# A change to a kernel

A Trainium2 kernel in raw Bass. Each change is traced through the code before it is run; then its result is given, and at the end why.

## The inputs

From the reference program:

~~~python
D_MODEL = 1024
BATCH = 1
SEQ = 512
DEPTH = 1
DEC_BATCH = 8
DEC_SEQ = 16
PAST_LEN = 1024
CHUNK = 64
GM_CHUNK = 128
GM_HEADS = 8
GM_HEAD_DIM = 128
GM_WIDTH = GM_HEADS * GM_HEAD_DIM
SSD_HEADS = 16
SSD_HEAD_DIM = 64
SSD_WIDTH = SSD_HEADS * SSD_HEAD_DIM
SSD_GROUPS = 2
SSD_STATE = 128
CONV_W = 4
CONV_DIM = SSD_WIDTH + 2 * SSD_GROUPS * SSD_STATE
D_MIX = GM_WIDTH + SSD_WIDTH
D_IN_PROJ = 2 * GM_WIDTH + SSD_WIDTH + CONV_DIM + SSD_HEADS
D_FF = 2816
N_MOD = 9
EPS = 1e-6
kernel_name = "hymba_gmlp_ssd_macaron_adaln_stream"
_drawn_inputs = setup_inputs
def setup_inputs(seed: int = 0) -> dict:
    key = jax.random.key(seed)
    ks = jax.random.split(key, 25)
    f32 = jnp.float32
    def nrm(k, shape, s):
        return jax.random.normal(k, shape, f32) * s
    dt0 = jnp.exp(jax.random.uniform(ks[17], (DEPTH, SSD_HEADS), f32, math.log(1e-3), math.log(1e-1)))
    return {
        "x_prompt": nrm(ks[0], (BATCH, SEQ, D_MODEL), 1.0),
        "x_sample": nrm(ks[1], (DEC_BATCH, DEC_SEQ, D_MODEL), 1.0),
        "state_ssm": nrm(ks[2], (DEPTH, DEC_BATCH, SSD_HEADS, SSD_HEAD_DIM, SSD_STATE), 0.1),
        "state_conv": nrm(ks[3], (DEPTH, DEC_BATCH, CONV_W - 1, CONV_DIM), 0.5),
        "c_prompt": nrm(ks[4], (BATCH, D_MODEL), 1.0),
        "c_sample": nrm(ks[5], (DEC_BATCH, D_MODEL), 1.0),
        "w_ada": nrm(ks[6], (DEPTH, D_MODEL, N_MOD * D_MODEL), 0.5 * D_MODEL ** -0.5),
        "b_ada": nrm(ks[7], (DEPTH, N_MOD * D_MODEL), 0.02),
        "norm_g": 1.0 + nrm(ks[8], (DEPTH, 3, D_MODEL), 0.02),
        "ffn_w1": nrm(ks[9], (DEPTH, 2, D_MODEL, 2 * D_FF), D_MODEL ** -0.5),
        "ffn_w2": nrm(ks[10], (DEPTH, 2, D_FF, D_MODEL), D_FF ** -0.5),
        "w_in": nrm(ks[11], (DEPTH, D_MODEL, D_IN_PROJ), D_MODEL ** -0.5),
        "gm_norm_g": 1.0 + nrm(ks[12], (DEPTH, GM_WIDTH), 0.02),
        "gm_ws": nrm(ks[13], (DEPTH, GM_HEADS, GM_CHUNK, GM_CHUNK), GM_CHUNK ** -0.5),
        "gm_b": 1.0 + nrm(ks[14], (DEPTH, GM_HEADS, GM_CHUNK), 0.02),
        "conv_w": nrm(ks[15], (DEPTH, CONV_W, CONV_DIM), CONV_W ** -0.5),
        "conv_b": nrm(ks[16], (DEPTH, CONV_DIM), 0.02),
        "dt_bias": dt0 + jnp.log(-jnp.expm1(-dt0)),
        "a_log": jnp.log(jax.random.uniform(ks[18], (DEPTH, SSD_HEADS), f32, 1.0, 16.0)),
        "d_skip": 1.0 + nrm(ks[19], (DEPTH, SSD_HEADS), 0.1),
        "ssd_norm_g": 1.0 + nrm(ks[20], (DEPTH, SSD_WIDTH), 0.02),
        "w_out": nrm(ks[21], (DEPTH, D_MIX, D_MODEL), D_MIX ** -0.5),
        "final_norm_g": 1.0 + nrm(ks[22], (D_MODEL,), 0.02),
        "w_ada_final": nrm(ks[23], (D_MODEL, 2 * D_MODEL), 0.5 * D_MODEL ** -0.5),
        "b_ada_final": nrm(ks[24], (2 * D_MODEL,), 0.02),
    }
def setup_inputs(seed=0):
    import zlib
    import numpy as np
    out = dict(_drawn_inputs(seed))
    spreads = {}
    factors = {'gm_norm_g': 8.398,
     'gm_b': 46.035,
     'd_skip': 5.295,
     'ssd_norm_g': 32.939,
     'final_norm_g': 2.875,
     'b_ada_final': 2.833}
    for name, (base, spread) in spreads.items():
        noise = np.random.default_rng([zlib.crc32(name.encode()), seed]).standard_normal(out[name].shape)
        drawn = base * np.exp(spread * noise) if base else spread * noise
        out[name] = __import__('jax').numpy.asarray(drawn.astype(out[name].dtype))
    for name, factor in factors.items():
        out[name] = (out[name] * factor).astype(out[name].dtype)
    return out
~~~

## The kernel

This version passes the check below. Parts that the changes do not touch are left out, as marked.

~~~python
from contextlib import ExitStack
import concourse.bass as bass
from concourse import mybir
F32 = mybir.dt.float32
F32R = mybir.dt.float32r
ACT = mybir.ActivationFunctionType
ALU = mybir.AluOpType
AX = mybir.AxisListType
P = 128
D_MODEL = 1024
SEQ = 512
DEC_BATCH = 8
DEC_SEQ = 16
TOK = SEQ + DEC_BATCH * DEC_SEQ
HALF = TOK // 2
BANK = 512
TT = TOK // P
ST = TT - 1
KD = D_MODEL // P
NSTR = 1 + DEC_BATCH
GRP = TOK // DEC_SEQ
D_FF = 2816
FF_TILES = D_FF // P
PARTS = (KD, KD, FF_TILES - 2 * KD)
# ... lines 25 to 31 left out
CONV_DIM = D_MODEL + 2 * SSD_G * NSTATE
CT = CONV_DIM // P
# ... lines 34 to 39 left out
MODT = (N_MOD + 2) * KD
# ... lines 41 to 51 left out
ADA_COLS = 2 * P
ADA_FIRST = 2 * D_MODEL // ADA_COLS
ADA_RING = 4
# ... lines 55 to 63 stand in the diff
                  y_prompt, y_sample, ssm_prompt, conv_prompt, ssm_sample, conv_sample, gm_v_sample):
    top = ExitStack()
    def sb(name, shape, dt=F32, stack=None):
        return (stack or top).enter_context(nc.sbuf_tensor(name, shape, dt))
    def ps(name, cols):
        return top.enter_context(nc.psum_tensor(name, [P, cols], F32))
    def sem(name):
        return top.enter_context(nc.semaphore(name))
    xT = sb("xT", [P, KD * TOK])
    hn_hi = sb("hn_hi", [P, KD * TOK], F32R)
    hn_lo = sb("hn_lo", [P, KD * TOK], F32R)
# ... lines 75 to 77 left out
    modc = sb("modc", [P, MODT, NSTR])
    gate = sb("gate", [P, 3, KD * GRP])
    par = sb("par", [P, N_PAR])
    ident = sb("ident", [P, P])
# ... lines 82 to 84 left out
    after = sb("after", [P, 2, P])
# ... lines 86 to 95 left out
    b_col = sb("b_col", [P, MODT])
    c_f32 = sb("c_f32", [P, KD, QUAD])
    quadsum = sb("quadsum", [P, NSTR])
    vecs = sb("vecs", [P, 3, HEADS])
    reg = ExitStack()
# ... lines 101 to 106 left out
    x_row = [sb(f"x_row{i}", [P, D_MODEL], stack=reg) for i in range(TT)]
    reg.close()
    reg = ExitStack()
    hid_hi = sb("hid_hi", [P, KD * TOK], F32R, reg)
# ... lines 111 to 117 stand in the diff
    ytm = sb("ytm", [P, TT * D_MODEL], stack=reg)
    sub = ExitStack()
# ... lines 120 to 127 left out
    conv_mem = ExitStack()
    tails = sb("tails", [P, CT, TAIL], stack=conv_mem)
# ... lines 130 to 136 stand in the diff
    h0s = [sb(f"h0s{i}", [P, DEC_BATCH, NSTATE], stack=sub) for i in range(H0_RING)]
    h0T = sb("h0T", [P, DEC_BATCH, P], stack=sub)
# ... lines 139 to 157 left out
    reg = ExitStack()
# ... lines 159 to 162 left out
    pB = ps("pB", 2 * BANK)
# ... lines 164 to 169 left out
    c_silu = sem("c_silu")
    c_tr, c_used, quads_done = sem("c_tr"), sem("c_used"), sem("quads_done")
# ... lines 172 to 178 stand in the diff
    w_in_sb = [sem(f"w_in_sb{i}") for i in range(2)]
    whi_done, wlo_done = sem("whi_done"), sem("wlo_done")
    unit_done = sem("unit_done")
# ... lines 182 to 190 left out
    nhi_ready, hn_ready = sem("nhi_ready"), sem("hn_ready")
    st_in, st_tr, st_done = sem("st_in"), sem("st_tr"), sem("st_done")
    dt_tr, dt_z_ready, dt_e_ready = sem("dt_tr"), sem("dt_z_ready"), sem("dt_e_ready")
    pad0_ready = sem("pad0_ready")
# ... lines 195 to 226 left out
    def kxn(w, k, n):
        return w[:, 0:k * n].rearrange("p (k n) -> p k n", n=n)
# ... lines 229 to 235 left out
    def by_group(ap3):
        return ap3.rearrange("p h (g t) -> p h g t", t=DEC_SEQ)
# ... lines 238 to 243 stand in the diff
    hout = [rT[:, 0:BANK], ssum[:, 0:BANK]]
    bblk = btm[:, 0:ST, :].rearrange("p c n -> p (c n)")
# ... lines 246 to 250 left out
    wout = w_out[0].rearrange("(k p) n -> p k n", p=P)
    wada = w_ada[0].rearrange("(k p) n -> p k n", p=P)
    wadaf = w_ada_final.rearrange("(k p) n -> p k n", p=P)
# ... lines 254 to 258 left out
    U_F0 = 0
    U_DT = ffn_units
# ... lines 261 to 263 left out
    U_OG = U_V + 2 * KD
    U_OY = U_OG + KD
    U_F1 = U_OY + KD
    U_END = U_F1 + ffn_units
    acc_h0, acc_h1 = acc[U_V % 2], acc[(U_V + 1) % 2]
    def unit_tiles(n, i=0):
        n += 2 * i if isinstance(i, int) else 0
        for base in (U_F0, U_F1):
            for kh in PARTS:
                base += 2 * kh
                if base <= n < base + KD:
                    return kh
                base += KD
# ... lines 277 to 286 stand in the diff
        def done(self, ins):
            ins.then_inc(self.s, 1)
            self.n += 1
            v = self.n if self.i is None else self.i * self.per + (self.n - self.start * self.per)
            self.eng.wait_ge(self.s, v)
    def repeat(eng, steps, per, start, stop, body):
        if stop - start == 1:
            body(start)
            return
        with eng.Fori(start, stop) as i:
            n0 = steps.n if steps else 0
            if steps:
                steps.i, steps.start, steps.per = i, start, per
            body(i)
            if steps:
                assert steps.n - n0 == per, (steps.n - n0, per)
                steps.n = n0 + per * (stop - start)
# ... lines 304 to 314 stand in the diff
        eng.wait_ge(acc_free[p], (n + 1 - p) // 2)
    LAST_SQUARE = {1: 0, 3: 1, 4: 2}
    ADDED0 = (0, KD, 2 * KD - 1, 3 * KD - 1, 4 * KD - 2)
    def wait(eng, s, v):
        if not isinstance(v, int) or v > 0:
            eng.wait_ge(s, v)
    block = top.enter_context(nc.Block())
    @block.sync
    def _(sp):
        def first_col(col):
            return col if isinstance(col, int) else sp.snap(col)
        def load_unit(n, i, rows, col):
            col = first_col(col)
# ... lines 328 to 364 stand in the diff
                    load_unit(n + d, i, src, i * (2 * P) + (col + d * P))
            return two
        def load_first(m):
            sp.dma_start(kxn(ada_raw[m % ADA_RING], KD, ADA_COLS),
                         wada[:, :, m * ADA_COLS:(m + 1) * ADA_COLS]).then_inc(ada_in[m % ADA_RING], 16)
        sp.dma_start(c_row[0:1, :], c_prompt).then_inc(setup_in, 16)
        sp.dma_start(c_row[1:NSTR, :], c_sample).then_inc(setup_in, 16)
        sp.dma_start(b_row[0:N_MOD * KD, :], b_ada[0].rearrange("(r c) -> r c", c=P)).then_inc(setup_in, 16)
        sp.dma_start(b_row[N_MOD * KD:MODT, :], b_ada_final.rearrange("(r c) -> r c", c=P)).then_inc(setup_in, 16)
        for r, src in ((R_NORM, norm_g[0].rearrange("a (r c) -> (a r) c", c=P)),
# ... lines 375 to 378 left out
            sp.dma_start(p_row[r:r + src.shape[0], :], src).then_inc(setup_in, 16)
        for q, src in enumerate((dt_bias, a_log, d_skip)):
            sp.dma_start(vecs[:, q, :], src[0].partition_broadcast(P)).then_inc(vecs_in, 16)
        for c in range(TT):
            src = x_prompt[0, c * P:(c + 1) * P, :] if c < ST else x_sample.rearrange("b t d -> (b t) d")
            sp.dma_start(x_row[c][:, :], src).then_inc(x_in[c], 16)
        for m in range(ADA_RING):
            load_first(m)
        for m in range(ADA_RING, ADA_FIRST):
            sp.wait_ge(ch_mm, m + 1 - ADA_RING)
# ... lines 389 to 391 left out
        sp.wait_ge(ch_tr, ADA_FIRST)
        sp.wait_ge(xt_tr, TT)
        sp.dma_start(st_row[:, :], state_conv[0].rearrange("b k c -> (b k) c")).then_inc(st_in, 16)
# ... lines 395 to 404 left out
        for d, col in ((0, COL_V), (1, COL_U)):
# ... lines 406 to 417 left out
        def vu(i):
            load_unit(U_V + 2, i, win, i * P + (COL_V + P))
# ... lines 420 to 426 stand in the diff
            cols = slice(f * P, (f + 1) * P)
            sp.dma_start(y_prompt[0].rearrange("(c p) d -> p c d", p=P)[:, :, cols],
                         y_row[:, 0:ST, cols]).then_inc(y_out, 16)
            sp.dma_start(y_sample.rearrange("b t d -> (b t) d")[:, cols], y_row[:, ST, cols]).then_inc(y_out, 16)
        sp.wait_ge(y_out, 2 * 16 * KD)
    @block.gpsimd
    def _(pool):
        st = Steps(pool, pool_step)
        def select(t, pattern, mult, base):
            st.done(nc.gpsimd.affine_select(out=t, in_=t, pattern=pattern, compare_op=ALU.is_ge, fill=0.0,
                                            base=base, channel_multiplier=mult))
        st.done(nc.gpsimd.memset(ident[:, :], 0.0))
        st.done(nc.gpsimd.affine_select(out=ident[:, :], in_=ident[:, :], pattern=[[-1, P]],
                                        compare_op=ALU.not_equal, fill=1.0, base=0, channel_multiplier=1))
# ... lines 441 to 455 left out
        def norm_samples(m, used0, shift, scale):
            pool.wait_ge(rms_mm, m + 1)
            if m != 4:
                nc.gpsimd.memset(ssum[:, :], 0.0).then_inc(ssum_zero, 1)
            pool.wait_ge(mod_ready, (1, 2, 2, 2, 3)[m])
            for f in range(KD):
                t = tms[f % 2]
                if f >= 2:
                    used0(f - 2)
                tv = by_stream(t[:, :])
                per_stream = [modc[:, q + f, 1:NSTR].unsqueeze(2).broadcast_to([P, DEC_BATCH, DEC_SEQ])
                              for q in (scale, shift)]
                st.done(nc.gpsimd.tensor_tensor(out=tv, in0=by_stream(xT[:, f * TOK + SEQ:(f + 1) * TOK]),
                                                in1=per_stream[0], op=ALU.mult))
                if f == 0:
                    pool.wait_ge(rs_ready, m + 1)
                st.done(nc.gpsimd.tensor_tensor(out=t[:, :], in0=t[:, :], in1=rT[:, SEQ:TOK], op=ALU.mult))
                nc.gpsimd.tensor_tensor(out=tv, in0=tv, in1=per_stream[1], op=ALU.add).then_inc(tms_ready, 1)
        norm_samples(0, lambda f: pool.wait_ge(hn_ready, f + 1), 0, KD)
        pool.wait_ge(unit_done, U_DT)
        for i in range(2):
            nc.gpsimd.memset(xpad[i][:, 0:CONV_W - 1], 0.0).then_inc(pad0_ready, 1)
        norm_samples(1, lambda f: pool.wait_ge(hn_ready, KD + f + 1), 3 * KD, 4 * KD)
        pool.wait_ge(tail_done, 1)
        pool.dma_start(conv_prompt[0, 0], tail_row[0:CONV_W - 1, :]).then_inc(tail_out, 16)
        pool.dma_start(conv_sample[0].rearrange("b k c -> (b k) c"), tail_row[CONV_W - 1:TAIL, :]).then_inc(tail_out, 16)
        for q in range(2):
# ... lines 483 to 494 left out
        norm_samples(3, lambda f: pool.wait_ge(hn_ready, 2 * KD + f + 1), 6 * KD, 7 * KD)
        norm_samples(4, lambda f: pool.wait_ge(of_ready, f + 1), 9 * KD, 10 * KD)
    @block.tensor
    def _(pe):
        mm = nc.tensor.matmul
        def unit(n, i, hi, lo, k_ready, ks=None):
            p, kt = n % 2, unit_tiles(n, i)
            wh, wl = kxn(whi[p], kt, P), kxn(wlo[p], kt, P)
            ks = range(kt) if ks is None else ks
            if ks[0] == 0:
                pe.wait_ge(wlo_done, i * 2 + (n + 1))
                wait(pe, acc_free[p], i + n // 2)
            for k in ks:
                k_ready(k)
                for t, (w, a) in enumerate(((wh, hi), (wh, lo), (wl, hi))):
                    for h in range(2):
                        last = mm(acc[p][:, h * BANK:h * BANK + HALF], w[:, k, :],
                                  a[:, k * TOK + h * HALF:k * TOK + (h + 1) * HALF],
                                  start=(k == 0 and t == 0), stop=(k == kt - 1 and t == 2))
            if ks[-1] == kt - 1:
                last.then_inc(unit_done, 1)
        def unit_by_halves(n, i, hi, lo, k_ready):
# ... lines 517 to 519 left out
            wait(pe, acc_free[p], i + n // 2)
# ... lines 521 to 534 left out
        def hn_wait(m):
            return lambda k: pe.wait_ge(hn_ready, m * KD + k + 1)
        def mean_square(m):
            out = acc[0] if m == 0 else pC
            j = LAST_SQUARE.get(m)
            pe.wait_ge(sq_added, ADDED0[m] + KD - (j is not None))
# ... lines 541 to 558 left out
        def to_tokens(out, src, used, v):
            wait(pe, used, v)
# ... lines 561 to 572 left out
        for c in range(TT):
            pe.wait_ge(x_in[c], 16)
            wait(pe, xt_done, c - 1)
            for f in range(KD):
                last = nc.tensor.transpose(acc[c % 2][:, f * P:(f + 1) * P], x_row[c][:, f * P:(f + 1) * P],
                                           ident[:, :])
# ... lines 579 to 595 stand in the diff
                last = mm(ch_cols[bank][:, f * NSTR:(f + 1) * NSTR], row[:, f * P:(f + 1) * P], quadsum[:, :],
                          start=True, stop=True)
            last.then_inc(ch_tr, 1)
# ... lines 599 to 601 left out
        for m in range(ADA_FIRST + 1):
            if m == ADA_FIRST:
                mean_square(0)
            if m < ADA_FIRST:
                wait(pe, ch_row, m - 1)
                first_rows(m)
            if m:
# ... lines 609 to 664 stand in the diff
        def x_pair(i):
            if after_first(i):
                unit(U_X, i, hn_hi, hn_lo, lambda k: None)
# ... lines 668 to 684 left out
        pe.wait_ge(conv_done, CT)
# ... lines 686 to 691 left out
        pe.wait_ge(xcv_ready, CT)
# ... lines 693 to 803 left out
        def mix(h):
            pe.wait_ge(vn_ready, h + 1)
            wait(pe, mix_used, h)
# ... lines 807 to 810 left out
        def vu(i):
# ... lines 812 to 814 left out
            to_tokens(pB, tmp[0], vc_ready, i).then_inc(vt_tr, 1)
# ... lines 816 to 823 left out
        to_tokens(pB, tmp[0], vc_ready, 0).then_inc(vt_tr, 1)
        vu(1)
        repeat(pe, None, 0, 2, KD, vu)
        for d in range(2):
            unit(U_OG + d, 0, gm_hi, gm_lo, lambda k: pe.wait_ge(gm_ready, KD - 1), ks=range(KD - 1))
# ... lines 829 to 840 left out
        def oy(i):
            for d in range(2):
                unit(U_OY + d, i, hn_hi, hn_lo, lambda k: pe.wait_ge(yfm_split, k + 1))
        repeat(pe, None, 0, 0, KD // 2 - 1, oy)
        unit(U_OY + KD - 2, 0, hn_hi, hn_lo, lambda k: None)
# ... lines 846 to 851 stand in the diff
        for f in range(KD):
# ... lines 853 to 857 left out
    def _(act):
        st = Steps(act, act_step)
        A = nc.scalar.activation
        def hi(n, i=0):
# ... lines 862 to 865 left out
            wait(act, unit_done, i * 2 + (n - 1))
            A(whi[p][:, 0:w], wraw[p][:, 0:w], ACT.Copy).then_inc(whi_done, 1)
        def done(n, i=0):
            act.wait_ge(unit_done, i * 2 + (n + 1))
# ... lines 870 to 872 left out
        def copy_r(m):
            act.wait_ge(r_tr, 2 * m + 1)
            A(rT[:, SEQ:TOK], pC[:, SEQ:TOK], ACT.Copy).then_inc(rs_ready, 1)
            act.wait_ge(r_tr, 2 * m + 2)
            A(rT[:, 0:SEQ], pC[:, 0:SEQ], ACT.Copy).then_inc(rinv_ready, 1)
# ... lines 878 to 884 left out
        def norm(m, hn0, shift, dst=None):
            for f in range(KD):
                b = modc[:, shift + f, 0:1]
                if dst is None:
# ... lines 889 to 891 left out
                    A(hn_hi[:, f * TOK + SEQ:(f + 1) * TOK], tms[f % 2][:, :], ACT.Copy).then_inc(nhi_ready, 1)
                else:
                    act.wait_ge(prod_ready, prod0[0] + f + 1)
                    wait(act, of_tr, f - 1)
                    A(dst[f % 2][:, 0:SEQ], tmp[f % 2][:, 0:SEQ], ACT.Identity, bias=b)
                    act.wait_ge(tms_ready, tms0[0] + f + 1)
                    A(dst[f % 2][:, SEQ:TOK], tms[f % 2][:, :], ACT.Copy).then_inc(of_ready, 1)
# ... lines 899 to 907 left out
        A(c_f32[:, :, 0:NSTR], c_cols, ACT.Copy).then_inc(c_used, 1)
        def copy_x(c):
            act.wait_ge(xt_tr, c + 1)
            A(xT[:, :].rearrange("p (f t) -> p f t", t=TOK)[:, :, c * P:(c + 1) * P],
              acc[c % 2][:, :].rearrange("p (f t) -> p f t", t=P), ACT.Copy).then_inc(xt_done, 1)
        def chunk_row(i, m, bank, row):
            act.wait_ge(ch_mm, i + (m + 1))
            A(row[:, :], ch_rows[bank], ACT.Copy).then_inc(ch_row, 1)
# ... lines 916 to 918 left out
        def first_square(f):
            wait(act, sq_added, f - 1)
            A(tmp[f % 2][:, :], tile(xT, f), ACT.Square).then_inc(sq_ready, 1)
        def first_row(m):
            wait(act, ch_tr, m - 1)
# ... lines 924 to 930 left out
        hi(U_F0)
        rms_root(0)
# ... lines 933 to 971 stand in the diff
                        elif last:
                            act.wait_ge(x_ready, i * 2 + (x0[0] + d + 1))
                            act.wait_ge(sq_added, i * 2 + (squares + d))
                            A(sq[:, :], tile(xT, i * 2 + d), ACT.Square).then_inc(sq_ready, 1)
                if part == 2:
# ... lines 977 to 982 stand in the diff
        norm(0, 0, 0)
        ffn(U_F0, 0, KD)
        rms_root(1)
        hi(U_DT + 1)
# ... lines 987 to 992 stand in the diff
        act.wait_ge(st_tr, 1)
        A(stT[:, :, :], pB[:, 0:CT * 24].rearrange("p (j r) -> p j r", r=24), ACT.Copy).then_inc(st_done, 1)
        def softplus():
            act.wait_ge(dt_z_ready, 1)
            st.done(A(dt_e[:, :], dt_z[:, :], ACT.Abs))
            st.done(A(dt_e[:, :], dt_e[:, :], ACT.Exp, scale=-1.0))
            A(dt_e[:, :], dt_e[:, :], ACT.Ln, bias=1.0).then_inc(dt_e_ready, 1)
        def xbc(n, i, j):
# ... lines 1001 to 1003 left out
            wait(act, conv_done, i * 2 + (j - 1))
            A(xpad[b][:, 3:3 + HALF], acc[p][:, 0:HALF], ACT.Copy)
            A(xpad[b][:, 3 + HALF:PAD_P], acc[p][:, BANK:BANK + SEQ - HALF], ACT.Copy)
            A(by_stream(xpad[b][:, PAD_P:PAD], PAD_S)[:, :, 3:PAD_S],
              by_stream(acc[p][:, BANK + SEQ - HALF:BANK + HALF]), ACT.Copy).then_inc(acc_free[p], 1)
# ... lines 1009 to 1012 left out
            if j < XT_:
                dst = tmp[b]
                wait(act, conv_tr, i * 2 + (j - 1))
# ... lines 1016 to 1020 left out
        def conv_out(i, j):
# ... lines 1022 to 1026 left out
            A(dst, pB[:, 0:TOK].rearrange("p (c n) -> p c n", c=TT), ACT.Copy).then_inc(conv_tr_used, 1)
# ... lines 1028 to 1079 left out
        def vu(i):
# ... lines 1081 to 1091 left out
            wait(act, vt_tr, i)
# ... lines 1093 to 1111 left out
        for f in range(KD):
            act.wait_ge(yp_ready, f + 1)
            A(tile(hn_hi, f), tmp[f % 2][:, :], ACT.Copy).then_inc(yhi_ready, 1)
# ... lines 1115 to 1118 left out
        for f in range(KD):
            if f:
                hi(U_OY + f + 1)
            wait(act, sq_added, ADDED0[3] + f)
# ... lines 1123 to 1127 left out
        x0[0] += KD
        rms_root(3)
# ... lines 1130 to 1135 stand in the diff
        act.wait_ge(mod_ready, 3)
        norm(4, 0, 9 * KD, y_fm)
    @block.vector
    def _(dve):
        V = nc.vector
        st = Steps(dve, dve_step)
# ... lines 1142 to 1148 left out
        def done(n, i=0):
            dve.wait_ge(unit_done, i * 2 + (n + 1))
# ... lines 1151 to 1181 left out
        def add_square(k, square=sq):
            dve.wait_ge(sq_ready, k + 1)
            V.tensor_tensor(out=ssum[:, :], in0=ssum[:, :], in1=square[:, :], op=ALU.add).then_inc(sq_added, 1)
# ... lines 1185 to 1187 left out
        def norm(m, shift, scale, to_hn=True):
# ... lines 1189 to 1194 left out
            for f in range(KD):
                if f == 1 and to_hn:
                    dve.wait_ge(ssum_zero, (1, 2, 0, 3)[m])
                if f + 1 < KD:
                    if f >= 1:
                        dve.wait_ge(*((hn_ready, nhi0[0] + f) if to_hn else (of_ready, f)))
# ... lines 1201 to 1209 left out
                V.tensor_tensor(out=hn_lo[:, b:c], in0=tms[f % 2][:, :], in1=hn_hi[:, b:c].bitcast(F32),
                                op=ALU.subtract).then_inc(hn_ready, 1)
# ... lines 1212 to 1214 left out
        V.tensor_copy(b_col[:, :], pB[:, BANK:BANK + MODT])
        st.done(V.tensor_copy(par[:, :], pB[:, BANK + P:BANK + P + N_PAR]))
# ... lines 1217 to 1222 stand in the diff
            V.tensor_tensor(out=modc[:, bass.ds(i * 2 + 2 * m, 2), :],
                            in0=ch_cols[bank].rearrange("p (f c) -> p f c", c=NSTR), in1=b, op=ALU.add
                            ).then_inc(ch_sum, 1)
        for m in range(1, ADA_FIRST, 2):
# ... lines 1227 to 1242 left out
        def spread_gate(q, factor):
            v = modc[:, (3 * q + 2) * KD:(3 * q + 3) * KD, :]
            g = gate[:, q, :].rearrange("p (f g) -> p f g", f=KD)
            V.tensor_scalar(out=g[:, :, 0:GRP - DEC_BATCH],
                            in0=v[:, :, 0:1].broadcast_to([P, KD, GRP - DEC_BATCH]),
                            scalar1=factor, scalar2=None, op0=ALU.mult)
            st.done(V.tensor_scalar(out=g[:, :, GRP - DEC_BATCH:GRP], in0=v[:, :, 1:NSTR],
                                    scalar1=factor, scalar2=None, op0=ALU.mult))
        dve.wait_ge(ch_sum, ADA_FIRST)
        norm_scale(R_NORM, KD).then_inc(mod_ready, 1)
        def ffn(u0, q, t0, sq0):
            first_one = u0 == U_F0
# ... lines 1255 to 1261 stand in the diff
                    done(n + 1, i)
                    evacuated(dve, n, i)
                    wait(dve, hid_ready, i + h0)
                    V.tensor_tensor(out=split2(hidp[:, :]), in0=split2(silg[:, :]), in1=halves(acc[(n + 1) % 2]),
                                    op=ALU.mult).then_inc(acc_free[(n + 1) % 2], 1)
# ... lines 1267 to 1297 stand in the diff
                            continue
                        lo(n + d + 1, i)
# ... lines 1300 to 1308 stand in the diff
        ffn(U_F0, 0, 0, KD)
# ... lines 1310 to 1315 stand in the diff
            V.tensor_copy(by_stream(xpad[b][:, PAD_P:PAD], PAD_S)[:, :, 0:3],
                          stT[:, bass.ds(i * 2 + j, 1), :].rearrange("p a (b k) -> p (a b) k", k=3))
            evacuated(dve, n, i)
            t = tails[:, bass.ds(i * 2 + j, 1), :].rearrange("p a r -> p (a r)")
# ... lines 1320 to 1322 left out
            wait(dve, xcv_ready, i * 2 + j)
# ... lines 1324 to 1343 left out
        for j in range(XT_, CT):
            if j == DT_AT:
                dve.wait_ge(dt_tr, 1)
                V.tensor_tensor(out=by_tile(dt_z),
                                in0=pC[:, 0:TT * 32].rearrange("p (c h) -> p c h", h=32)[:, :, 16:32],
                                in1=per_head[0], op=ALU.add).then_inc(dt_z_ready, 1)
# ... lines 1350 to 1362 left out
        def make_wd(s):
            c, g, h0, x = parts(s)
# ... lines 1365 to 1368 left out
        def make_xdt(s):
            c, g, h0, x = parts(s)
# ... lines 1371 to 1373 left out
        def make_g(s):
            c, g, h0, x = parts(s)
# ... lines 1376 to 1383 left out
        def add_before(s):
            c, g, h0, x = parts(s)
# ... lines 1386 to 1389 left out
        def add_within(s):
            c, g, h0, x = parts(s)
# ... lines 1392 to 1399 left out
        for a, b, src in ((0, n_p, pB[:, :]), (n_p, TT * SSD_G, pC[:, BANK:BANK + SSD_G * P])):
# ... lines 1401 to 1404 left out
        for s in range(ST * SSD_G):
            c, g, h0, x = parts(s)
# ... lines 1407 to 1488 left out
        for kind, src in enumerate((pB, pC)):
# ... lines 1490 to 1607 left out
~~~

## The check

Each version is built for the chip and then run in the instruction-level simulator with its race detector on. The run must end, and the outputs must be finite and agree with the reference within bounds. A version can fail by a data race, a semaphore race, a deadlock, NaN or inf, wrong values, a read of memory that it has not written, or a refusal by the build. The simulator fills memory that was never written with NaN and refuses most reads of bytes that still belong to an earlier tile.

## Change 1, to the kernel above

~~~diff
--- before.py
+++ after.py
@@ -55,9 +55,8 @@
 QUAD = 32
 ADA_MAIN = N_MOD * D_MODEL // ADA_COLS
 ADA_ALL = (N_MOD + 2) * D_MODEL // ADA_COLS
-CH_PAIR = (ADA_FIRST, ADA_FIRST + PARTS[0] + KD // 2, ADA_FIRST + PARTS[0] + PARTS[1] + KD)
-CH_DOWN = (CH_PAIR[0] + PARTS[0], CH_PAIR[1] + PARTS[1])
-CH_LAST = ADA_MAIN - CH_PAIR[2]
+QUADS = (ADA_ALL - ADA_FIRST) // 4
+Q_GAP = (6, 7)
 def trunk_program(nc, x_prompt, x_sample, state_ssm, state_conv, c_prompt, c_sample, w_ada, b_ada, norm_g,
                   ffn_w1, ffn_w2, w_in, gm_norm_g, gm_ws, gm_b, conv_w, conv_b, dt_bias, a_log, d_skip,
                   ssd_norm_g, w_out, final_norm_g, w_ada_final, b_ada_final,
@@ -111,7 +110,7 @@
     hid_lo = sb("hid_lo", [P, KD * TOK], F32R, reg)
     silg = sb("silg", [P, TOK], stack=reg)
     hidp = sb("hidp", [P, TOK], stack=reg)
-    sraw = sb("sraw", [P, KD * ADA_COLS], stack=reg)
+    sraw = [sb(f"sraw{j}", [P, KD * ADA_COLS], stack=reg) for j in range(4)]
     srow = sb("srow", [P, ADA_COLS], stack=reg)
     reg.close()
     reg = ExitStack()
@@ -130,7 +129,7 @@
     tail_row = sb("tail_row", [TAIL, CONV_DIM], stack=conv_mem)
     xpad = [sb(f"xpad{i}", [P, PAD], stack=conv_mem) for i in range(2)]
     cacc = sb("cacc", [P, PAD], stack=conv_mem)
-    sb("st_above_ffn", [P, 4480], stack=conv_mem)
+    sb("st_above_ffn", [P, 6880], stack=conv_mem)
     stT = sb("stT", [P, CT, TAIL - 3], stack=conv_mem)
     st_row = sb("st_row", [TAIL - 3, CONV_DIM], stack=conv_mem)
     conv_mem.close()
@@ -172,7 +171,8 @@
     par_tr = sem("par_tr")
     xt_tr, xt_done = sem("xt_tr"), sem("xt_done")
     ada_in = [sem(f"ada_in{i}") for i in range(ADA_RING)]
-    s_in = sem("s_in")
+    s_in = [sem(f"s_in{j}") for j in range(4)]
+    q_mm, q_row, q_tr, q_sum = sem("q_mm"), sem("q_row"), sem("q_tr"), sem("q_sum")
     ch_mm, ch_row, ch_tr, ch_sum = (
         sem("ch_mm"), sem("ch_row"), sem("ch_tr"), sem("ch_sum"))
     mod_ready = sem("mod_ready")
@@ -238,6 +238,7 @@
     def by_stream(ap, n=DEC_SEQ):
         return ap.rearrange("p (b t) -> p b t", t=n)
     ch_rows = [pC[:, i * BANK:i * BANK + ADA_COLS] for i in range(2)]
+    q_rows, q_cols = pB[:, 0:ADA_COLS], pB[:, BANK:BANK + 2 * P]
     ch_cols = [pB[:, i * BANK:i * BANK + 2 * NSTR] for i in range(2)]
     xdt, xds = sq[:, 0:HG * HDIM], xadd[:, 0:HG * HDIM]
     yt1, yt2 = tmp[0][:, 0:HG * HDIM], tmp[1][:, 0:HG * HDIM]
@@ -277,10 +278,10 @@
         return KD
     def part_unit(u0, part):
         return u0 + sum(2 * kh + KD for kh in PARTS[:part])
-    def chunks_of(u0, part):
-        if u0 == U_F0:
-            return (CH_LAST if part == 2 else PARTS[part]), CH_PAIR[part]
-        return (PARTS[0], ADA_MAIN) if part == 0 else (0, None)
+    QUAD_ROWS = {(U_F0, 0): {3: 0, 7: 1}, (U_F0, 1): {3: 3, 7: 4}, (U_F1, 0): {4: 8}}
+    QUAD_COLS = {(U_F0, 0): {4: 0}, (U_F0, 1): {0: 2, 4: 3}, (U_F0, 2): {0: 5}, (U_F1, 0): {1: 7, 5: 8}}
+    DOWN_ROWS = {(U_F0, 0): 2, (U_F0, 1): 5}
+    DOWN_COLS = {(U_F0, 0): 1, (U_F0, 1): 4}
     class Steps:
         def __init__(self, eng, s):
             self.eng, self.s, self.n, self.i, self.start, self.per = eng, s, 0, None, 0, 0
@@ -304,11 +305,18 @@
                 steps.i = None
     def after_first(i):
         return not isinstance(i, int) or i > 0
-    def repeat_peeled(eng, stop, body, n):
-        peel = n in (U_F0, U_F1)
-        if peel:
-            body(0)
-        repeat(eng, None, 0, int(peel), stop, body)
+    def pairs_of(eng, u0, part, body, rows_done, last_alone):
+        kh, rows = PARTS[part], QUAD_ROWS.get((u0, part), {})
+        alone = set(QUAD_COLS.get((u0, part), {})) | ({0} if part == 0 else set()) | ({kh - 1} if last_alone else set())
+        i = 0
+        while i < kh:
+            stop = i + 1
+            while i not in alone and stop < kh and stop not in alone and stop - 1 not in rows:
+                stop += 1
+            repeat(eng, None, 0, i, stop, body)
+            i = stop
+            if i - 1 in rows:
+                rows_done(rows[i - 1])
     def evacuated(eng, n, i=0):
         eng.wait_ge(acc_free[n % 2], i + (n // 2 + 1))
     def all_evacuated(eng, p, n):
@@ -328,37 +336,37 @@
             wait(sp, wlo_done, n - 1 + i * 2)
             k = unit_tiles(n, i)
             sp.dma_start(kxn(wraw[n % 2], k, P), rows[:, :, bass.ds(col, P)]).then_inc(w_in_sb[n % 2], 16)
-        def load_chunk(i, m, src, m0):
-            col = first_col(i * ADA_COLS + (m - m0) * ADA_COLS)
-            wait(sp, ch_mm, i + m)
-            sp.dma_start(kxn(sraw, KD, ADA_COLS), src[:, :, bass.ds(col, ADA_COLS)]).then_inc(s_in, 16)
+        def load_chunk(m):
+            src, c = (wada, m) if m < ADA_MAIN else (wadaf, m - ADA_MAIN)
+            j, quad = m % 4, (m - ADA_FIRST) // 4
+            wait(sp, q_mm, quad)
+            sp.dma_start(kxn(sraw[j], KD, ADA_COLS), src[:, :, c * ADA_COLS:(c + 1) * ADA_COLS]).then_inc(s_in[j], 16)
         def load_ffn(u0, a):
+            m = ADA_FIRST if u0 == U_F0 else ADA_FIRST + 4 * QUADS - 4
             for part, kh in enumerate(PARTS):
                 n, h0 = part_unit(u0, part), PART0[part]
-                def pair(i, n=n, h0=h0, part=part, chunk=None, src=wada, m0=0):
+                def pair(i, n=n, h0=h0, part=part):
                     if not isinstance(i, int) or n + i > U_F0:
                         load_unit(n, i, w1[a], i * P + h0 * P)
                         load_unit(n + 1, i, w1[a], i * P + (D_FF + h0 * P))
-                    if chunk is not None:
-                        load_chunk(i, chunk, src, m0)
-                have = 0
-                if u0 == U_F0:
-                    have = CH_LAST if part == 2 else kh
-                    if part == 0:
-                        pair(0, chunk=CH_PAIR[0])
-                    repeat(sp, None, 0, int(part == 0), have, lambda i: pair(i, chunk=CH_PAIR[part]))
-                elif part == 0:
-                    have = kh
-                    repeat(sp, None, 0, 0, kh, lambda i: pair(i, chunk=ADA_MAIN, src=wadaf, m0=ADA_MAIN))
+                have = (8, 8, 4)[part] if u0 == U_F0 else (4, 0, 0)[part]
+                for i in range(have):
+                    pair(i)
+                    load_chunk(m)
+                    m += 1
                 if have < kh:
                     repeat(sp, None, 0, have, kh, pair)
                 n += 2 * kh
                 def down(i, n=n, h0=h0, kh=kh, part=part):
                     for d in range(2):
                         load_unit(n + d, i, w2[a, :, h0:h0 + kh, :], i * (2 * P) + d * P)
-                    if u0 == U_F0 and part < 2:
-                        load_chunk(i, CH_DOWN[part], wada, 0)
-                repeat(sp, None, 0, 0, KD // 2, down)
+                if u0 == U_F0 and part < 2:
+                    for i in range(KD // 2):
+                        down(i)
+                        load_chunk(m)
+                        m += 1
+                else:
+                    repeat(sp, None, 0, 0, KD // 2, down)
         def load_two(n, src, col):
             def two(i):
                 for d in range(2):
@@ -420,7 +428,11 @@
             load_unit(U_V + 3, i, win, i * P + (COL_U + P))
         repeat(sp, None, 0, 0, KD - 1, vu)
         repeat(sp, None, 0, 0, KD // 2, load_two(U_OG, wout[:, 0:KD, :], 0))
-        repeat(sp, None, 0, 0, KD // 2, load_two(U_OY, wout[:, KD:2 * KD, :], 0))
+        for i in range(KD // 2):
+            load_two(U_OY, wout[:, KD:2 * KD, :], 0)(i)
+            if i == 0:
+                sp.wait_ge(unit_done, U_OY)
+            load_chunk(ADA_FIRST + 4 * Q_GAP[1] + i)
         load_ffn(U_F1, 1)
         for f in range(KD):
             sp.wait_ge(of_done, f + 1)
@@ -579,17 +591,30 @@
             last.then_inc(xt_tr, 1)
         pe.wait_ge(c_used, 1)
         pe.wait_ge(quads_done, 1)
+        def quad_rows(quad):
+            for j in range(4):
+                pe.wait_ge(s_in[j], 16 * (quad + 1))
+            if quad == 0:
+                pe.wait_ge(ch_sum, ADA_FIRST)
+            else:
+                pe.wait_ge(q_row, quad)
+            for k in range(KD):
+                for j in range(4):
+                    last = mm(q_rows[j * QUAD:(j + 1) * QUAD, :], c_f32[:, k, :], kxn(sraw[j], KD, ADA_COLS)[:, k, :],
+                              start=(k == 0), stop=(k == KD - 1))
+            last.then_inc(q_mm, 1)
+        def quad_cols(quad):
+            pe.wait_ge(q_row, quad + 1)
+            wait(pe, q_sum, quad)
+            for t in range(2):
+                last = nc.tensor.transpose(q_cols[:, t * P:(t + 1) * P], srow[:, t * P:(t + 1) * P], ident[:, :])
+            last.then_inc(q_tr, 1)
         def cond_rows(bank, raw):
             for k in range(KD):
                 q = k % (P // QUAD)
                 last = mm(ch_rows[bank][q * QUAD:(q + 1) * QUAD, :], c_f32[:, k, :], kxn(raw, KD, ADA_COLS)[:, k, :],
                           start=(k < P // QUAD), stop=(k >= KD - P // QUAD))
             last.then_inc(ch_mm, 1)
-        def chunk_rows(i, m, bank):
-            pe.wait_ge(s_in, i * 16 + 16 * (m - ADA_FIRST + 1))
-            if isinstance(i, int) and m == ADA_FIRST:
-                pe.wait_ge(ch_row, m)
-            cond_rows(bank, sraw)
         def chunk_cols(i, m, bank, row):
             pe.wait_ge(ch_row, i + (m + 1))
             for f in range(2):
@@ -609,56 +634,51 @@
                 wait(pe, ch_sum, m - 2)
                 chunk_cols(0, m - 1, (m - 1) % 2, ada_row[(m - 1) % 2])
         def ffn(u0, m, t0):
-            first_one = u0 == U_F0
             for part, kh in enumerate(PARTS):
                 n = part_unit(u0, part)
-                def pair(i, n=n, chunk=None):
-                    first_pair = not after_first(i) and n == u0
-                    if first_pair:
+                def pair(i, n=n, cols=QUAD_COLS.get((u0, part), {})):
+                    if not after_first(i) and n == u0:
                         two_units(n, hn_wait(m))
-                    else:
-                        unit(n, i, hn_hi, hn_lo, lambda k: None)
-                    if chunk is not None:
-                        chunk_rows(i, chunk, 0)
-                    if not first_pair:
-                        unit(n + 1, i, hn_hi, hn_lo, lambda k: None)
-                    if chunk is not None:
-                        pe.wait_ge(ch_sum, i + chunk)
-                        chunk_cols(i, chunk, 0, srow)
-                have, chunk = chunks_of(u0, part)
-                if have:
-                    repeat_peeled(pe, have, lambda i: pair(i, chunk=chunk), n)
-                if have < kh:
-                    repeat(pe, None, 0, have, kh, pair)
+                        return
+                    unit(n, i, hn_hi, hn_lo, lambda k: None)
+                    if isinstance(i, int) and i in cols:
+                        quad_cols(cols[i])
+                    unit(n + 1, i, hn_hi, hn_lo, lambda k: None)
+                pairs_of(pe, u0, part, pair, quad_rows, False)
                 def hid_wait(k, have=t0 + PART0[part], kh=kh):
                     if k in (0, kh - 1):
                         pe.wait_ge(hid_ready, have + (kh if k else kh - 1))
-                def down(i, n=n + 2 * kh, part=part, final=False):
-                    chunk = CH_DOWN[part] if first_one and part < 2 else None
+                def down(i, n=n + 2 * kh, final=False, quad=None):
                     unit(n, i, hid_hi, hid_lo, hid_wait)
-                    if chunk is not None:
-                        chunk_rows(i, chunk, 0)
+                    if quad is not None:
+                        quad_cols(quad)
                     if final:
                         unit_by_halves(n + 1, i, hid_hi, hid_lo, hid_wait)
                     else:
                         unit(n + 1, i, hid_hi, hid_lo, hid_wait)
-                    if chunk is not None:
-                        pe.wait_ge(ch_sum, i + chunk)
-                        chunk_cols(i, chunk, 0, srow)
-                repeat(pe, None, 0, 0, KD // 2 - (part == 2), down)
+                quad = DOWN_COLS.get((u0, part))
+                if quad is not None:
+                    down(0, quad=quad)
+                repeat(pe, None, 0, int(quad is not None), KD // 2 - (part == 2), down)
                 if part == 2:
                     down(KD // 2 - 1, final=True)
+                if (u0, part) in DOWN_ROWS:
+                    quad_rows(DOWN_ROWS[u0, part])
         spread_r(0)
         ffn(U_F0, 0, 0)
         mean_square(1)
         spread_r(1)
         pe.wait_ge(st_in, 16)
+        pe.wait_ge(q_sum, Q_GAP[0])
         for j in range(CT):
-            last = mm(pB[:, j * 24:(j + 1) * 24], st_row[0:24, j * P:(j + 1) * P], ident[0:24, 0:24],
+            last = mm(pB[:, BANK + j * 24:BANK + (j + 1) * 24], st_row[0:24, j * P:(j + 1) * P], ident[0:24, 0:24],
                       start=True, stop=True)
         last.then_inc(st_tr, 1)
+        quad_rows(Q_GAP[0])
         two_units(U_DT, hn_wait(1))
         pe.wait_ge(st_done, 1)
+        quad_cols(Q_GAP[0])
+        pe.wait_ge(q_sum, Q_GAP[0] + 1)
         def conv_tr_tile(p, i, j, src=None):
             pe.wait_ge(xcv_ready, i * 2 + (j + 1))
             to_tokens(pB, tmp[p] if src is None else src, conv_tr_used, i * 2 + j).then_inc(conv_tr, 1)
@@ -846,6 +866,7 @@
         unit_by_halves(U_OY + KD - 1, 0, hn_hi, hn_lo, lambda k: None)
         mean_square(3)
         spread_r(3)
+        quad_rows(Q_GAP[1])
         ffn(U_F1, 2, FF_TILES)
         mean_square(4)
         spread_r(4)
@@ -933,39 +954,29 @@
         hi(U_F0 + 1)
         first_row(ADA_FIRST - 1)
         copy_r(0)
-        def stream_row(i, m):
-            if not (isinstance(i, int) and m == ADA_FIRST):
-                act.wait_ge(ch_tr, i + m)
-            chunk_row(i, m, 0, srow)
+        def quad_row(quad):
+            act.wait_ge(q_mm, quad + 1)
+            wait(act, q_tr, quad)
+            A(srow[:, :], q_rows, ACT.Copy).then_inc(q_row, 1)
         def ffn(u0, t0, squares):
             first_one = u0 == U_F0
             for part, kh in enumerate(PARTS):
                 n = part_unit(u0, part)
                 h0 = t0 + PART0[part]
-                def pair(i, n=n, h0=h0, chunk=None):
+                def pair(i, n=n, h0=h0):
                     if after_first(i) or n != u0:
                         hi(n + 1, i)
                     done(n, i)
                     wait(act, hid_ready, i + h0)
                     A(split2(silg[:, :]), halves(acc[n % 2]), ACT.Silu).then_inc(acc_free[n % 2], 1)
                     hi(n + 2, i)
-                    if chunk is not None:
-                        stream_row(i, chunk)
                     evacuated(act, n + 1, i)
                     A(tile(hid_hi, i), hidp[:, :], ACT.Copy).then_inc(hhi_ready, 1)
-                have, chunk = chunks_of(u0, part)
-                if have:
-                    repeat_peeled(act, min(have, kh - 1), lambda i: pair(i, chunk=chunk), n)
-                if have < kh - 1:
-                    repeat(act, None, 0, have, kh - 1, pair)
-                pair(kh - 1, chunk=chunk if have == kh else None)
+                pairs_of(act, u0, part, pair, quad_row, True)
                 n += 2 * kh
                 def down(i, n=n, last=(part == 2), part=part):
-                    chunk = CH_DOWN[part] if first_one and part < 2 else None
                     for d in range(2):
                         hi(n + d + 1, i)
-                        if d == 0 and chunk is not None:
-                            stream_row(i, chunk)
                         if last and d and isinstance(i, int):
                             act.wait_ge(sq_added, i * 2 + (squares + d))
                             last_square(1 if first_one else 4, i * 2 + (x0[0] + d + 1))
@@ -977,6 +988,8 @@
                     sqrt_table()
                 repeat(act, None, 0, 0, KD // 2 - 1, down)
                 down(KD // 2 - 1)
+                if (u0, part) in DOWN_ROWS:
+                    quad_row(DOWN_ROWS[u0, part])
             x0[0] += KD
         x0 = [0]
         act.wait_ge(mod_ready, 1)
@@ -987,6 +1000,7 @@
         copy_r(1)
         act.wait_ge(mod_ready, 2)
         norm(1, 0, 3 * KD)
+        quad_row(Q_GAP[0])
         done(U_DT)
         A(sq[96:P, :].rearrange("p (h x) -> p h x", h=2), halves(acc[U_DT % 2])[96:P], ACT.Copy
           ).then_inc(acc_free[U_DT % 2], 1)
@@ -1130,6 +1144,7 @@
         hi(U_F1 + 1)
         copy_r(3)
         norm(3, 0, 6 * KD)
+        quad_row(Q_GAP[1])
         ffn(U_F1, FF_TILES, ADDED0[4])
         rms_root(4)
         copy_r(4)
@@ -1217,6 +1232,13 @@
         V.tensor_reduce(out=quadsum[:, :], in_=ident[:, :].rearrange("p (q c) -> p c q", c=QUAD)[:, 0:NSTR, :],
                         axis=AX.X, op=ALU.add).then_inc(quads_done, 1)
         st.done(V.memset(ssum[:, :], 0.0))
+        def quad_sum(quad):
+            dve.wait_ge(q_tr, quad + 1)
+            base = 2 * ADA_FIRST + 8 * quad
+            V.tensor_tensor(out=modc[:, base:base + 8, :].rearrange("p (j t) c -> p j t c", t=2),
+                            in0=q_cols.rearrange("p (t j c) -> p j t c", t=2, c=QUAD)[:, :, :, 0:NSTR],
+                            in1=b_col[:, base:base + 8].rearrange("p (j t) -> p j t", t=2).unsqueeze(3
+                                ).broadcast_to([P, 4, 2, NSTR]), op=ALU.add).then_inc(q_sum, 1)
         def chunk_sum(i, m, bank):
             dve.wait_ge(ch_tr, i + (m + 1))
             b = b_col[:, bass.ds(i * 2 + 2 * m, 2)].unsqueeze(2).broadcast_to([P, 2, NSTR])
@@ -1255,7 +1277,7 @@
             for part, kh in enumerate(PARTS):
                 n = part_unit(u0, part)
                 h0 = t0 + PART0[part]
-                def pair(i, n=n, h0=h0, chunk=None):
+                def pair(i, n=n, h0=h0, cols=QUAD_COLS.get((u0, part), {})):
                     if after_first(i) or n != u0:
                         lo(n + 1, i)
                     lo(n + 2, i)
@@ -1267,31 +1289,25 @@
                     dve.wait_ge(hhi_ready, i + (h0 + 1))
                     V.tensor_tensor(out=tile(hid_lo, i), in0=hidp[:, :], in1=tile(hid_hi, i).bitcast(F32),
                                     op=ALU.subtract).then_inc(hid_ready, 1)
-                    if chunk is not None:
-                        chunk_sum(i, chunk, 0)
-                have, chunk = chunks_of(u0, part)
-                if have:
-                    repeat_peeled(dve, min(have, kh - 1), lambda i: pair(i, chunk=chunk), n)
-                if have < kh - 1:
-                    repeat(dve, None, 0, have, kh - 1, pair)
-                pair(kh - 1, chunk=chunk if have == kh else None)
+                    if isinstance(i, int) and i in cols:
+                        quad_sum(cols[i])
+                pairs_of(dve, u0, part, pair, lambda quad: None, True)
                 n += 2 * kh
                 if first_one and part == 0:
-                    dve.wait_ge(ch_sum, 3 * KD // 2)
+                    dve.wait_ge(q_sum, 1)
                     spread_gate(0, 0.5)
                 if first_one and part == 2:
-                    dve.wait_ge(ch_sum, ADA_MAIN)
+                    dve.wait_ge(q_sum, Q_GAP[0])
                     spread_gate(1, 1.0)
-                    spread_gate(2, 0.5)
                     for row, scale in ((R_NORM + KD, 4 * KD), (R_NORM + 2 * KD, 7 * KD)):
                         ins = norm_scale(row, scale)
                     ins.then_inc(mod_ready, 1)
                 if not first_one and part == 0:
-                    dve.wait_ge(ch_sum, ADA_ALL)
+                    dve.wait_ge(q_sum, QUADS)
                     norm_scale(R_FINAL, 10 * KD).then_inc(mod_ready, 1)
                 last = part == 2
-                def down(i, n=n, last=last, part=part):
-                    chunk = CH_DOWN[part] if first_one and part < 2 else None
+                quad = DOWN_COLS.get((u0, part))
+                def down(i, n=n, last=last, quad=quad):
                     for d in range(2):
                         if last and d and isinstance(i, int):
                             add_gated_by_halves(1 if first_one else 4, n + d + 2 * i, q)
@@ -1300,9 +1316,11 @@
                         add_gated(n + d, i, i * 2 + d, q, last)
                         if last:
                             add_square(i * 2 + (sq0 + d))
-                    if chunk is not None:
-                        chunk_sum(i, chunk, 0)
-                repeat(dve, st, 0 if last else 2, 0, KD // 2 - 1, down)
+                    if quad is not None and isinstance(i, int) and i == 0:
+                        quad_sum(quad)
+                if quad is not None:
+                    down(0)
+                repeat(dve, st, 0 if last else 2, int(quad is not None), KD // 2 - 1, down)
                 down(KD // 2 - 1)
         dve.wait_ge(mod_ready, 1)
         norm(0, 0, KD)
@@ -1310,6 +1328,9 @@
         r_of(1)
         lo(U_DT + 1)
         norm(1, 3 * KD, 4 * KD)
+        quad_sum(Q_GAP[0])
+        dve.wait_ge(q_sum, Q_GAP[0] + 1)
+        spread_gate(2, 0.5)
         dve.wait_ge(st_done, 1)
         def xbc(n, i, j):
             b = j % 2
~~~

### Trace

1. Hunks in order.
- Constants: `CH_*` become `QUADS`, `Q_GAP = (6, 7)`.
- `sraw` becomes four [P, 2048] fp32 buffers. `st_above_ffn` grows from 4480 to 6880 columns.
- `s_in` becomes four semaphores; `q_mm, q_row, q_tr, q_sum` are new.
- `q_rows` is pB bank 0, columns 0:256. `q_cols` is pB bank 1, columns 0:256.
- Quad tables and `pairs_of` replace `chunks_of` and `repeat_peeled`.
- SP: `load_chunk(m)` per chunk, plus a loading loop in the OY section.
- PE: `quad_rows`, `quad_cols`, calls in `ffn`, the state transposes moved to `pB[:, BANK + j * 24 ...]`, and gap quads 6 and 7.
- ACT: `quad_row` in `ffn`, after `norm(1, ...)` and after `norm(3, ...)`.
- DVE: `quad_sum`, new `q_sum` waits, `spread_gate(2, 0.5)` moved after quad 6.

2. Quad arithmetic. ADA_FIRST = 2048/256 = 8 and ADA_ALL = 11*1024/256 = 44, so QUADS = 9. Quad q holds chunks 8+4q to 11+4q and modc tiles 16+8q to 23+8q. Quad 0 is tiles 16..23, which `spread_gate(0, 0.5)` reads after `q_sum` 1. Quads 2, 3 and 5 are tiles 32..39, 40..47 and 56..63, read after `q_sum` 6. Quad 6 is 64..71, the third gate, read after 7. Quads 7 and 8 are 72..87, read after 9. Every consumer has its tiles.

3. Do the loads supply the right chunk numbers? In U_F0 the counts are 8+4, 8+4, 4 = 28 chunks, quads 0..6. The OY loop loads `ADA_FIRST + 4 * 7 + i`, chunks 36..39. F1 begins at 8+36-4 = 40 and loads four. Buffer j = m % 4 is received once per quad, so `s_in[j] >= 16 * (quad + 1)` is exact. The reload waits `q_mm >= quad`, incremented by the last matmul of the previous quad, and matmuls complete in program order. No other increment can meet the wait.

4. Can the loops deadlock? Part 0: PE runs pairs 0, 1..3, then `quad_rows(0)`; pair 4 alone does `quad_cols(0)` between its units; pairs 5..7 follow, then `quad_rows(1)`. ACT breaks at the same row points, after pair 3 and after pair 7. SP at i=4 waits `q_mm` 1, and everything PE needs up to pair 3 was issued before. DVE runs `quad_sum(0)` at the end of pair 4. Down 0 takes quad 1, then the rows of quad 2 follow the downs. Part 1 uses columns 2 and 3 at pairs 0 and 4, rows 3 and 4, column 4 in down 0 and row 5 after the downs; part 2 takes column 5 at pair 0. F1 takes column 7 at pair 1, row 8 after pair 4 and column 8 at pair 5. The body's integer test always sees an integer at those pairs, because they are in `alone`. Counts agree throughout.

5. Are the matmul forms sound? `quad_rows` puts four accumulation groups in one bank, each in its own quadrant, with `start=(k == 0)`. The Trainium skill's PSUM page says a first matmul clears bits by bank × quadrant, so the four groups are independent. The transposed column layout is t*128 + j*32 + c, and `quad_sum` reads `(t j c)` into `(j t)`: tile 2j+t of each quad. It matches.

6. Bank sharing between quads: rows of quad q+1 may overwrite bank 0 only after `q_row` q+1, the ACT copy. ACT overwrites `srow` after `q_tr`. PE overwrites `q_cols` after `q_sum`. The first quad waits `ch_sum` 8, which releases the old `ch_cols`. These pairs are ordered.

7. Gap 6 on PE: `pe.wait_ge(q_sum, Q_GAP[0])`, then twelve matmuls to `pB[:, BANK + j * 24:BANK + (j + 1) * 24]`. CT = (1024+512)/128 = 12, so they fill bank 1 columns 0..287. `st_tr` rises. Then `quad_rows(6)` writes bank 0 columns 0..255. Who reads the state transposes?

8. ACT after `norm(1, ...)` runs `quad_row(6)`, `done(U_DT)`, the sq copy, then `act.wait_ge(st_tr, 1)` and `A(stT[:, :, :], pB[:, 0:CT * 24].rearrange("p (j r) -> p j r", r=24), ACT.Copy)`. The ACT hunk ends at the sq copy, with only the `quad_row` line added, and the next ACT hunk begins far below. The read is therefore still `pB[:, 0:288]`, which is bank 0, while the writer is now in bank 1. No rebinding of `pB` is printed.

9. What does that read return? Columns 0..255 hold quad 6's rows from `c_f32` and `sraw`, unrelated to the convolution state. Columns 256..287 lie beyond `q_rows`. Printed writers of bank 0 before this point are `ch_cols` (18 columns) and `q_rows` (256 columns); the parameter and bias transposes are at BANK and above. In the old code the state matmuls themselves wrote 256..287. Some setup lines and the definition of `c_cols` are left out, but eight tiles of nine columns, or even of 32, end by column 256. So 32 columns most likely have never been written and hold NaN.

10. Is this read also a race? ACT has passed `q_mm` 7 in `quad_row(6)`, so PE's bank 0 writes are finished, and PE's next pB write, `quad_cols(6)`, waits `st_done`. The order holds; only the contents are wrong.

11. Where does it go? Columns 256..287 belong to stT tiles j=10 (r 16..23) and all of j=11, and the columns of j 0..9 hold finite nonsense. DVE copies stT into the three leading columns of each sample stream in `xpad`. The convolution would carry wrong contents of stT into the SSD outputs and y_sample.

12. Memory. FFN region end: 40960+5120+32768+1024 = 79872 bytes from its base, against 55296 before. `stT` and `st_row` move up 9600 bytes. Lines 120 to 127, which decide whether they clear `sraw`, are left out, so an overlap cannot be judged. The OY loads reuse memory under the SSD buffers behind `unit_done >= U_OY`; those last readers are also mostly left out.

13. Weighing. The bank mismatch between the state matmuls and the stT copy is certain on every schedule. The version is expected to fail there. Since columns 256..287 appear unwritten, the likely symptom is NaN arising at the ACT copy. Its cause is a read of unwritten PSUM, so that classification is the nearest rival. Plain wrong values would follow only if an unseen setup line wrote those columns. A race from the unseen layout ranks below.

Verdict before the run: it produces NaN or inf (chance of passing: 4 in 100).

### Result

The version failed with a data race.

~~~text
RaceCondition: Single-core race (core 0)
READ(sraw0) without proper synchronization with prior op WRITE(xpad1) which is Pool instruction #49, but this READ is only synchronized with Pool instructions through #47.
Prior Instruction I-766 :  PL Memset out=[dt.float32@xpad1_set:[[667, 128], [1, 3]]] mode=Const constant=0  update:S[pad0_ready]++1
Current Instruction I-3136 :  PE Matmult out=[dt.float32@pB_set:[[1024, 32], [1, 256]]] in=[dt.float32@sraw0_set+512:[[2048, 128], [1, 256]], dt.float32@c_f32_set+64:[[256, 128], [1, 32]]] start_tensor_calc=False stop_tensor_calc=False tile_size=(128, 32) tile_position=(0, 0) 
~~~

## Trying a fix

The message says that a matmul of `quad_rows`, reading `sraw0` at column 512 (k = 2), is not ordered after Pool's `xpad1` memset; the two share bytes. Pool memsets once `unit_done` reaches `U_DT`, after the first FFN's last unit. The change put `quad_rows(Q_GAP[0])` later still, so quad 6 is read while `xpad` may be written; the new `st_above_ffn` shifts only `stT` and `st_row`. The memsets must wait for quad 6's last matmul, `q_mm` 7. ACT and DVE already follow it through `q_row` and `q_tr`, so Pool is the place. Steps 7 to 9 found a second fault: the state transposes moved to `BANK`, but the `stT` copy still reads bank 0. It must read at `BANK`.

~~~diff
--- before.py
+++ after.py
@@ -486,4 +486,5 @@
         norm_samples(0, lambda f: pool.wait_ge(hn_ready, f + 1), 0, KD)
         pool.wait_ge(unit_done, U_DT)
+        pool.wait_ge(q_mm, Q_GAP[0] + 1)
         for i in range(2):
             nc.gpsimd.memset(xpad[i][:, 0:CONV_W - 1], 0.0).then_inc(pad0_ready, 1)
@@ -1006,5 +1007,5 @@
           ).then_inc(acc_free[U_DT % 2], 1)
         act.wait_ge(st_tr, 1)
-        A(stT[:, :, :], pB[:, 0:CT * 24].rearrange("p (j r) -> p j r", r=24), ACT.Copy).then_inc(st_done, 1)
+        A(stT[:, :, :], pB[:, BANK:BANK + CT * 24].rearrange("p (j r) -> p j r", r=24), ACT.Copy).then_inc(st_done, 1)
         def softplus():
             act.wait_ge(dt_z_ready, 1)
~~~

`q_mm` 7 comes from quad 6's last matmul, so both memsets follow every read of `sraw`. In the printed code PE needs nothing from Pool's later `norm_samples(1, ...)` to get there, so no cycle appears. The copy now takes the 288 written columns before `quad_cols(6)`, which waits `st_done`. The main remaining risk is the reuse of SSD memory by quad 7's loads behind `unit_done >= U_OY`, whose last readers are partly left out. Chance of passing: 73 in 100.

The patched version passed the check.

The run confirms that the two hunks together pass; neither was tested alone, and nothing was run on a chip. The wait cures the race; it also holds `norm_samples(1, ...)`, which follows it in Pool's order, until quad 6's last matmul. Allocating `st_above_ffn` before `xpad` would not be enough at its 6880 columns: the two `xpad` buffers and `cacc` would then take the 3 * 2668 = 8004 bytes just below `stT`, and with `stT` just above the FFN region both memsets would still fall inside `sraw3`. "ACT and DVE already follow it through `q_row` and `q_tr`" is wrong for ACT: its own `act.wait_ge(q_mm, quad + 1)` orders it. "Both memsets follow every read of `sraw`" holds only up to quad 6: quads 7 and 8 read `sraw` after the memsets, once their own loads have rewritten it.

## Why change 1 failed

The deciding rule is the Trainium skill's architecture overview: engines run independently and meet only through semaphores, so unsynchronised access is a hazard. In the passing kernel Pool's wait protected `sraw`: the last chunk it held before the convolution was multiplied inside the `U_F0` pairs. A chip could be harmed: an early memset zeroes loaded weights and spoils the third gate's values.

The trace in hindsight. Step 12 stopped too soon: "an overlap cannot be judged". Within the convolution memory it asked only about `stT` and `st_row`, and no step visited Pool's memsets or the wait before them. By the message's 667-column `xpad` rows, `xpad1` begins about 2*2668 + 27520 = 32856 bytes below `stT`. The four `sraw` buffers and `srow` fill the last 32768 + 1024 = 33792 bytes of the FFN region. With `stT` just above that region, as the name `st_above_ffn` suggests, `xpad1` starts inside `sraw0`. That, with the new quad after `ffn(U_F0, 0, 0)`, pointed to the race.

Steps 7 to 9 found a real second fault, which the patched version mends. Its NaN outcome was not run. Step 13 ranked it first, yet ACT's `quad_row(6)` waits for `q_mm` 7, so PE's racing read comes before the `stT` copy.

To carry over. When a change moves a buffer's last use past a phase boundary, list every engine and DMA queue that reuses those bytes under another name, and check that its first access is ordered after the new last use, directly or through a chain of waits, and not only after the old boundary.
